# A change to a kernel

A Trainium2 kernel in Tile. Each change is traced through the code before it is run; then its result is given, and at the end why.

## The inputs

From the reference program:

~~~python
D_MODEL = 1024
BATCH = 1
SEQ = 256
DEPTH = 2
HEAD_DIM = 64
N_HEADS_A = D_MODEL // (2 * HEAD_DIM)
N_HEADS_B = D_MODEL // (2 * HEAD_DIM)
N_HEADS_C = D_MODEL // (2 * HEAD_DIM)
A_WIDTH = N_HEADS_A * HEAD_DIM
B_WIDTH = N_HEADS_B * HEAD_DIM
HYB_IN = 3 * A_WIDTH + 3 * B_WIDTH + N_HEADS_B
DIFF_QK = 2 * N_HEADS_C * HEAD_DIM
DIFF_V = N_HEADS_C * 2 * HEAD_DIM
D_FF = 2816
CONV_WIDTH = 3
ROPE_THETA = 10000.0
DILATED_PATTERNS = ((128, 1), (512, 4), (2048, 16))
BLOCK_Q = 128
NORM_EPS = 1e-6
SUBLN_EPS = 1e-5
N_EVEN = (DEPTH + 1) // 2
N_ODD = DEPTH // 2
CHUNK = 64
Q_BLOCK = 128
EPS = 1e-6
A_HEADS = 8
A_NOPE = 64
A_ROPE = 32
A_VDIM = 64
A_QLORA = 256
A_KVLORA = 128
B_HEADS = 4
B_DIM = 64
POOL_WINDOWS = (2, 4, 8, 16)
POOL_CH = 64
A_WIDTH_2 = A_HEADS * A_VDIM
B_WIDTH_2 = B_HEADS * B_DIM
C_WIDTH = len(POOL_WINDOWS) * POOL_CH
D_MIX = A_WIDTH_2 + B_WIDTH_2 + C_WIDTH
A_IN = A_QLORA + A_KVLORA + A_ROPE
B_IN = 3 * B_WIDTH_2
D_IN = A_IN + B_IN + C_WIDTH
def setup_inputs(seed=0):
    out = dict(first_inputs(seed))
    for name, value in second_inputs(seed + 1).items():
        if name != "x":
            out[name + "_2"] = value
    return out
def setup_inputs(seed=0):
    import zlib
    import numpy as np
    out = dict(_drawn_inputs(seed))
    spreads = {}
    factors = {'q_norm_g_2': 5.3,
     'kv_norm_g_2': 3.049,
     'final_g_2': 21.821,
     'pool_scale_2': 2.824,
     'b_group_2': 15.222}
    for name, (base, spread) in spreads.items():
        noise = np.random.default_rng([zlib.crc32(name.encode()), seed]).standard_normal(out[name].shape)
        drawn = base * np.exp(spread * noise) if base else spread * noise
        out[name] = __import__('jax').numpy.asarray(drawn.astype(out[name].dtype))
    for name, factor in factors.items():
        out[name] = (out[name] * factor).astype(out[name].dtype)
    return out
~~~

## The kernel

This version passes the check below. Parts that the changes do not touch are left out, as marked.

~~~python
import math
from contextlib import ExitStack, contextmanager, nullcontext
import numpy as np
import concourse.bass as bass
import concourse.tile as tile
from concourse import mybir
from concourse._compat import with_exitstack
F32 = mybir.dt.float32
F32R = mybir.dt.float32r
BF = mybir.dt.bfloat16
I32 = mybir.dt.int32
AF = mybir.ActivationFunctionType
OP = mybir.AluOpType
AX = mybir.AxisListType
PSUM = bass.MemoryType.PSUM
P = 128
S = 256
NT = 2
D = 1024
KD = D // P
# ... lines 21 to 34 stand in the diff
    def add(name, a, part=1):
        a = np.asarray(a, f).reshape(P, -1)
        offs[name] = (part, sum(c.shape[1] for c in cols[part]), a.shape[1])
        cols[part].append(a)
    i = np.arange(P)
    add("ident", np.eye(P), 0)
    def by_tile(t):
        return t.reshape(NT, P, -1).transpose(1, 0, 2)
    inv = (f(1.0) / (f(10000.0) ** (np.arange(0, 64, 2, dtype=f) / f(64)))).astype(f)
    ang = (np.arange(S, dtype=f)[:, None] * inv[None, :]).astype(f)
    cos, sin = np.cos(ang).astype(f), np.sin(ang).astype(f)
    cs = np.concatenate([cos, cos], 1)
    sn = np.concatenate([-sin, sin], 1)
# ... lines 48 to 51 left out
    qp, kp = np.arange(S)[:, None], np.arange(S)[None, :]
    dlt = qp - kp
    cnt = (dlt <= 128).astype(int) + (dlt % 4 == 0) + (dlt % 16 == 0)
    cnt = np.where(dlt >= 0, cnt, 0)
    lm = np.where(cnt > 0, np.log(np.maximum(cnt, 1)), NEG).astype(f)
    add("maskA", np.concatenate([lm[:P, :P], lm[P:, :]], 1))
    def diag(m):
        return np.concatenate([m, np.zeros((P, P)), m], 1)
    add("causal", diag(np.where(i[None, :] <= i[:, None], 0.0, NEG)))
    tri = (i[:, None] <= i[None, :]).astype(f)
    add("ntri", -np.concatenate([tri, np.ones((P, P), f)], 1))
    sel = np.zeros((P, 8), f)
# ... lines 64 to 66 left out
    inv = (f(10000.0) ** (-np.arange(0, 32, 2, dtype=f) / f(32))).astype(f)
    ang = (np.arange(S, dtype=f)[:, None] * inv[None, :]).astype(f)
    cos, sin = np.cos(ang).astype(f), np.sin(ang).astype(f)
    cs = np.concatenate([cos, cos], 1)
    sn = np.concatenate([-sin, sin], 1)
    sc = f(96.0 ** -0.5)
    add("ropeq", np.tile(np.concatenate([cs, -sn], 1).T * sc, (2, 1)), 2)
    add("cosk2", by_tile(cs), 2)
    add("sink2", by_tile(sn), 2)
    add("chunk", diag(np.where(i[None, :] // 64 <= i[:, None] // 64, 0.0, NEG)), 2)
    add("strictT", np.where(i[:, None] < i[None, :], 0.0, NEG), 4)
    add("below", i[:, None] < i[None, :], 4)
    add("nge", -(i[:, None] >= i[None, :]).astype(f), 2)
    pool = np.zeros((4, S, S), f)
    for g, w in enumerate((2, 4, 8, 16)):
        for t in range(S):
            lo = max(0, t - w + 1)
            pool[g, lo:t + 1, t] = f(1.0) / f(min(t + 1, w))
# ... lines 85 to 90 stand in the diff
_GAINS = ["ffn_norm", "norm1_g_2", "norm2_g_2", "final_norm", "q_norm_g_2", "kv_norm_g_2", "pool_scale_2", "diff_subln"]
def halves(qkT):
    return [(qkT[s, 0, :], qkT[s, 1, :]) for s in (slice(0, 64), slice(64, 128))]
class Net:
    def __init__(self, ctx, tc, a, out):
        self.tc, self.nc, self.a, self.out = tc, tc.nc, a, out
        nc = self.nc
        pool = lambda name, bufs=1, **kw: ctx.enter_context(tc.tile_pool(name=name, bufs=bufs, **kw))
        self.cp = pool("consts")
        self.acc = pool("acc", 4, space=PSUM)
        self.ps = pool("ps", 2, space=PSUM)
        self.sm = pool("small", 2)
        self.h = self.cp.tile([P, NT, D], F32, name="h")
# ... lines 104 to 107 left out
        for tt in range(NT):
# ... lines 109 to 112 left out
        self.mw, self.ready = [], []
        self.feed = lambda: None
    def load_gains(self, names, eng=None):
        nc = self.nc
        views = [self.a[n] if len(self.a[n].shape) > 1 else self.a[n].rearrange("(o n) -> o n", o=1) for n in names]
        m = sum(v.shape[0] * v.shape[1] // P for v in views)
        t = self.cp.tile([P, m], F32, name="gains%d" % len(names))
        with self.pool("rows") as pl:
            rows = pl.tile([m, P], F32, name="rows")
            c = 0
            for name, v in zip(names, views):
                n = v.shape[1] // P
                (eng or nc.sync).dma_start(rows[c:c + v.shape[0] * n], v.rearrange("l (k p) -> (l k) p", p=P))
                for l in range(v.shape[0]):
                    self.gains[name, l] = t[:, c:c + n]
                    c += n
            pt = self.ps.tile([P, m], F32, name="pb")
# ... lines 130 to 133 left out
    def load_const(self, part, pool, **kw):
        self.const[part] = pool.tile(list(_CONST[part].shape), F32, name="const%d" % part, **kw)
        self.nc.sync.dma_start(self.const[part], self.a["consts%d" % part])
    def c(self, name):
        part, o, n = _OFF[name]
        return self.const[part][:, o:o + n]
    def pool(self, name, bufs=1, side="left"):
        return self.tc.tile_pool(name=name, bufs=bufs, side=side, reuse_waits="tile")
# ... lines 142 to 157 left out
    def masks(self):
# ... lines 159 to 164 left out
        self.identb, self.onesb, self.none = mk("identb", BF), mk("onesb", BF), self.cp.tile([P, 1], F32, name="none")
# ... lines 166 to 183 left out
    def weights(self, srcs, shape, t=None):
        if t is None:
            t = self.wp.tile([P, 2048], F32, name="x")
        v = t[:, :int(np.prod(shape))].rearrange("p (a b) -> p a b", a=shape[0])
        c = 0
        for src in srcs:
            self.nc.sync.dma_start(v[:, :, c:c + src.shape[2]], src)
            c += src.shape[2]
        return v
# ... lines 193 to 197 left out
        for dst, of in parts or [(v, lambda t: t)]:
# ... lines 199 to 201 left out
    def split_w(self, srcs, shape, n=1, eng=None):
# ... lines 203 to 207 left out
        of = w.rearrange("p a b -> p (a b)")
# ... lines 209 to 249 left out
        for hf in range(2):
# ... lines 251 to 258 left out
    def prep_T(self, pool, g, bufs=2):
# ... lines 260 to 271 left out
    def big(self, pl, bufs=2):
# ... lines 273 to 278 left out
        ps = [self.acc.tile([P, 512], F32, name="acc") for _ in range(NT)]
# ... lines 280 to 300 left out
        ps = [[self.acc.tile([P, 512], F32, name="acc") for _ in range(2)] for _ in range(NT)]
# ... lines 302 to 316 left out
        for hf in range(2):
# ... lines 318 to 320 left out
    def rope(self, x, d, tt, kind, r):
        nc = self.nc
        _, nh, w = x.shape
# ... lines 324 to 336 left out
        pt = self.ps.tile([P, 2, S], F32, name="pb")
# ... lines 338 to 353 left out
        for tt, (c0, c1) in enumerate(((0, 128), (128, 384))):
# ... lines 355 to 363 left out
        for tt, (c0, c1) in enumerate(((0, 128), (128, 384))):
# ... lines 365 to 368 left out
        pt = self.ps.tile([P, 384], F32, name="pb")
# ... lines 370 to 374 left out
    def pv_pair(self, pTs, v, hi, lo):
        nc = self.nc
        po = self.ps.tile([P, S], F32, name="pb")
# ... lines 378 to 385 left out
    def hybrid(self):
        nc, a = self.nc, self.a
        w = a["hyb_w_in"][0]
        with self.pool("hyb") as pl:
# ... lines 390 to 393 left out
            first = self.proj_chunk(nT, w, [(0, 512)])
# ... lines 395 to 397 left out
            rs = self.stats()
# ... lines 399 to 405 left out
            sl = lambda hp: slice(hp * P, hp * P + P)
# ... lines 407 to 416 left out
            mask = self.c("maskA")
# ... lines 418 to 441 left out
            pc = self.ps.tile([P, S], F32, name="pb")
# ... lines 443 to 452 left out
            mask = self.c("causal")
# ... lines 454 to 469 left out
    def diff(self):
# ... lines 471 to 473 left out
        with self.pool("diff") as pl:
# ... lines 475 to 478 left out
            with self.behind():
                rs = self.stats()
# ... lines 481 to 495 left out
            mask = self.c("causal")
# ... lines 497 to 515 left out
    def diff_heads(self, pl, q, k, v, mask, nlam, gs, g, oT, finish):
        nc = self.nc
        o = pl.tile([P, NT, 2, P], F32, name="o", bufs=2)
        ps = []
# ... lines 520 to 532 left out
        for hh in range(2):
            c = slice(hh * P, hh * P + P)
            pT = self.probs_T(ps[hh])
            po = self.ps.tile([P, NT, P], F32, name="pb")
# ... lines 537 to 543 left out
        nc.vector.tensor_reduce(ss, sq, axis=AX.X, op=OP.add)
        r = self.rstd(ss.rearrange("p t h -> p (t h)"), P, 1e-5, "rsd")
        r = r.rearrange("p (t h) -> p t h", t=NT)
        for tt in range(NT):
            nc.vector.tensor_tensor(o[:, tt], o[:, tt], r[:, tt, :, None].to_broadcast([P, 2, P]), OP.mult)
        def finish():
            pt = self.ps.tile([P, 2, S], F32, name="pb")
# ... lines 551 to 556 left out
    def ffn(self, l):
        nc, a = self.nc, self.a
        wu, wd = a["ffn_w_up"][l], a["ffn_w_down"][l]
        NF = FF // P
        NG = NF // 2
        with self.pool("ffn", 2) as pl:
            cw = pl.tile([4 * NF, P], F32, name="cw", bufs=1)
# ... lines 564 to 567 left out
            with self.behind():
                rs = self.stats()
            rB = self.row_of(rs, pl)
            rB = rB.to_broadcast([P, 2, S])
            pt = self.ps.tile([P, 4 * NF], F32, name="pb")
            nc.tensor.transpose(pt, cw, self.ident[0:4 * NF, 0:4 * NF])
            cv = pl.tile([P, 4, NF], F32, name="cv", bufs=1)
            nc.vector.tensor_copy(cv.rearrange("p j f -> p (j f)"), pt)
            po = [[self.acc.tile([P, 512], F32, name="acc") for _ in range(2)] for _ in range(NT)]
            def up(g):
                with self.behind(nT_split) if g == 1 else nullcontext():
                    ws = [self.split_w([wu[:, o + g * 256:o + g * 256 + 256].rearrange("(k p) n -> p k n", p=P)],
                                       (KD, 256), 2 if g == 0 else 1, nc.gpsimd if g == 0 and o else None) for o in (0, FF)]
                pg = self.ps.tile([P, 2, S], F32, name="pa")
                pu = self.ps.tile([P, 2, S], F32, name="pb")
# ... lines 583 to 593 left out
                for f in range(2):
                    sc = lambda j: cv[:, j, 2 * g + f:2 * g + f + 1]
# ... lines 596 to 607 left out
            def down(g, hid):
                wh, wl = self.split_w([wd[g * 256:g * 256 + 256, :].rearrange("(k p) n -> p k n", p=P)], (2, D))
                for hf in range(2):
                    for tt in range(NT):
                        for f in range(2):
                            t = slice(tt * P, tt * P + P)
                            n = slice(hf * 512, hf * 512 + 512)
                            self.mm3(po[tt][hf], (hid[0][:, f, t], hid[1][:, f, t]), (wh[:, f, n], wl[:, f, n]),
                                     start=g == 0 and f == 0, stop=g == NG - 1 and f == 1)
            prev = None
            for g in range(NG):
                hid = up(g)
                if prev is not None:
# ... lines 621 to 623 left out
            self.residual(po)
    def mixer2(self, l):
        nc, a = self.nc, self.a
        w = a["w_in_2"][l]
        with self.pool("hring2", 2) as self.hp, self.pool("mixT") as pt, \
# ... lines 629 to 632 left out
            if l == 0:
                g1 = self.g01
            v = self.mw.pop(0)
            self.ready = [self.split(v[:, k:k + 2]) for k in (0, 2)]
            with self.behind() if l == 0 else nullcontext():
                nT = self.prep_T(pt, g1, 1)
                rs = self.stats()
            if l == 0:
                with self.tc.issue_after(self.lo.ins):
# ... lines 642 to 648 stand in the diff
                rs = r3
            rB = self.row_of(rs, pl)
            gq, gkv, gp = self.g("q_norm_g_2", l), self.g("kv_norm_g_2", l), self.g("pool_scale_2", l)
            pw = pl.tile([P, 2, P], F32, name="pw")
            nc.gpsimd.memset(pw, 0.0)
            for r in range(2):
                nc.scalar.dma_start(pw[r * 64:r * 64 + 64, :, r * 64:r * 64 + 64],
                                    a["pool_w_2"][l].rearrange("(g r) c d -> r c g d", r=2)[r])
            ps = self.proj_chunk(nT, w, [(0, 416)], 2)
            kr = pl.tile([P, NT, 2, 64], F32, name="kr")
            cn = pl.tile([P, NT, 384], F32, name="cn")
            for tt in range(NT):
                ss = self.sm.tile([P, 2], F32, name="ss2")
                for j, (c0, c1) in enumerate(((0, 256), (256, 384))):
                    nc.scalar.activation(cn[:, tt, c0:c1], ps[tt][:, c0:c1], AF.Square, scale=rs[:, tt:tt + 1],
                                         accum_out=ss[:, j:j + 1])
                r = self.rstd(ss, [256, 128], EPS, "rs2")
                for j, (c0, c1) in enumerate(((0, 256), (256, 384))):
                    nc.vector.tensor_scalar(cn[:, tt, c0:c1], ps[tt][:, c0:c1], rs[:, tt:tt + 1], r[:, j:j + 1],
                                            op0=OP.mult, op1=OP.mult)
                self.rope(ps[tt][:, None, 384:416], kr[:, tt, 0:1, 0:32], tt, "k2", rs[:, tt:tt + 1])
# ... lines 670 to 673 left out
            for j, scale in ((0, 0.125), (1, 1.0)):
                po = self.acc.tile([P, 2, S], F32, name="acc")
                wj = self.mw.pop(0)
                for hp in range(2):
                    wh, wl = self.split(wj[:, :, hp * P:hp * P + P])
                    for k in range(KD):
                        self.mm3(po[:, hp, :], (wh[:, k, :], wl[:, k, :]), (nT[0][:, k, :], nT[1][:, k, :]),
                                 start=k == 0, stop=k == KD - 1)
                self.feed()
                t = pl.tile([P, 2, S], F32, name="qkb%d" % j)
                nc.vector.scalar_tensor_tensor(t, po, scale, rB.to_broadcast([P, 2, S]), op0=OP.mult, op1=OP.mult)
                qkb.append(t)
            cT = pl.tile([P, 2, 3, S], F32R, name="cT")
            cT = [cT[:, j] for j in range(2)]
            pq = self.ps.tile([P, 2, S], F32, name="pb")
            pk = self.ps.tile([P, 2, S], F32, name="pb")
            for tt in range(NT):
                t = slice(tt * P, tt * P + P)
                for k in range(3):
                    nc.tensor.transpose(pq[:, k, t] if k < 2 else pk[:, 0, t], cn[:, tt, k * P:(k + 1) * P],
                                        self.ident)
                nc.tensor.transpose(pk[:, 1, t], kr[:, tt].rearrange("p a b -> p (a b)"), self.ident)
            for k in range(3):
                self.split_act(cT[0][:, k, :], cT[1][:, k, :], pq[:, k, :] if k < 2 else pk[:, 0, :],
# ... lines 698 to 709 left out
            for hp in range(4):
# ... lines 711 to 717 left out
                po = self.ps.tile([P, 2, S], F32, name="pa")
                for part in range(2):
                    for k in range(2):
                        c = 512 * k + 256 * part + P * (hp % 2)
                        x = [t[:, c:c + P] for t in uq]
                        self.mm3(po[:, part, :], x, (cT[0][:, k, :], cT[1][:, k, :]), start=k == 0, stop=k == 1)
                for s, r in ((lo, 0), (hi, 1)):
                    nc.scalar.activation(Q[s, hp, r, :], po[s, 0, :], AF.Copy, scale=96.0 ** -0.5)
                    nc.vector.tensor_tensor(Q[s, hp, 1 - r, :], po[s, 1, :], rope[s, :], OP.mult)
            v = pl.tile([P, NT, 512], F32, name="v2")
            wk = self.split(self.mw.pop(0), 1024, [
                (lambda t: t.rearrange("p (a h c) -> p a h c", a=2, h=8),
                 lambda t: t[:, 0].rearrange("p (h a c) -> p a h c", a=2, h=8))])
            self.feed()
            ck = [t[:, 2, :] for t in cT]
            for j in range(2):
                po = self.acc.tile([P, 2, S], F32, name="acc")
                for i in range(2):
                    h = 4 * j + 2 * i
                    self.mm3(po[:, i, :], [t[:, 64 * h:64 * h + P] for t in wk], ck, start=True, stop=True)
                nc.scalar.activation(K[lo, 2 * j:2 * j + 2, 0, :], po[lo], AF.Copy)
                nc.vector.tensor_copy(K[hi, 2 * j:2 * j + 2, 1, :], po[hi])
            for tt in range(NT):
                po = self.acc.tile([P, 512], F32, name="acc")
                self.mm3(po, [t[:, tt * P:tt * P + P] for t in ck], [t[:, 512:] for t in wk], start=True,
                         stop=True)
                nc.scalar.activation(v[:, tt, :], po, AF.Copy)
            mask = self.c("chunk")
            self.spool = self.acc
            latent = lambda hp: [self.probs(sc, mask) for sc in self.scores([(Q[:, hp, r], K[:, hp, r]) for r in range(2)])]
            first = latent(0), stick0
            vb, u = (pl.tile([P, NT, 256], F32, name=name) for name in ("vb2", "u2"))
            ps = self.proj_chunk(nT, w, [(928, 512)], 2)
            for tt in range(NT):
                nc.scalar.activation(vb[:, tt, :], ps[tt][:, 0:256], AF.Copy, scale=rs[:, tt:tt + 1])
                nc.scalar.activation(u[:, tt, :], ps[tt][:, 256:512], AF.Copy, scale=rs[:, tt:tt + 1])
            oT = self.big(pt, 1)
            for hp, stick in ((0, 0), (1, 1), (2, None), (3, None)):
                pTs = latent(hp) if hp else first[0]
                self.pv_pair(pTs, v[:, :, hp * P:hp * P + P], oT[0][:, hp, :], oT[1][:, hp, :])
                if stick is not None:
                    pTs = self.stick_pair(stick, qkb) if stick else first[1]
                    c = 4 + stick
                    self.pv_pair(pTs, vb[:, :, stick * P:stick * P + P], oT[0][:, c, :], oT[1][:, c, :])
            self.spool = None
            self.pooling(pl, pw, u, gp, oT)
            self.out_proj(oT, None, 1)
        self.feed = lambda: None
    def mixer_weights(self, l):
        a = self.a
        rows = lambda w, k0, k, c0, c1: w[k0 * P:(k0 + k) * P, c0:c1].rearrange("(k p) n -> p k n", p=P)
        w, wo = a["w_in_2"][l], a["w_out_2"][l]
        ws = ([rows(w, k0, 4, 0, 416) for k0 in (0, 4)] + [rows(w, 0, KD, c, c + 256) for c in (416, 672)] +
# ... lines 771 to 799 stand in the diff
        for tt in range(NT):
            nc.tensor.matmul(pr[:, tt * P:(tt + 1) * P], rs[:, tt:tt + 1].to_broadcast([P, P]), self.ident,
                             start=True, stop=True)
        rB = pool.tile([P, 1, S], F32, name="rB", bufs=1)
        nc.vector.tensor_copy(rB[:, 0, :], pr)
        return rB
    def stick_pair(self, hp, qkb):
        nc = self.nc
        below, nge = self.belowb, self.c("nge")
        pTs = []
        for r in range(2):
            s = slice(r * 64, r * 64 + 64)
# ... lines 812 to 816 left out
            e = self.wk.tile([P, 384], F32, name="p", bufs=4)
# ... lines 818 to 821 left out
            for c0 in (0, 256):
                nc.vector.tensor_tensor(e[:, c0:c0 + P], e[:, c0:c0 + P], below, OP.mult)
            nc.tensor.matmul(z, nge, e, start=False, stop=True, skip_group_check=True)
            nc.tensor.matmul(z[:, 128:256], self.none.to_broadcast([P, P]), e[:, 256:384], start=False, stop=True, skip_group_check=True)
            for c0 in (0, 256):
                nc.tensor.matmul(z[:, c0:c0 + P], self.identb, self.strictb, start=False, stop=True,
                                 skip_group_check=True)
            aT = self.wk.tile([P, 384], F32, name="pT", bufs=4)
            nc.scalar.activation(aT, z, AF.Exp)
            pTs.append(aT)
        return pTs
    def pooling(self, pl, pw, u, gp, oT):
        nc = self.nc
        self.load_const(3, pl, tag="cT")
        pm = self.c("pool").rearrange("p (g n) -> p g n", g=4)
        for hp in range(2):
            po = self.ps.tile([P, S], F32, name="pb")
            for r in range(2):
                g = 2 * hp + r
                nc.tensor.matmul(po[r * 64:r * 64 + 64, :], u[:, 0, g * 64:g * 64 + 64], pm[:, g, 0:256],
                                 start=True, stop=True)
            for r in range(2):
                g = 2 * hp + r
                nc.tensor.matmul(po[r * 64:r * 64 + 64, 128:256], u[:, 1, g * 64:g * 64 + 64], pm[:, g, 256:384],
                                 start=False, stop=True, skip_group_check=True)
            dT = self.wk.tile([P, 384], F32, name="dT", tag="p", bufs=4)[:, :S]
            nc.vector.tensor_copy(dT, po)
            py = self.ps.tile([P, S], F32, name="pb")
            nc.tensor.matmul(py, pw[:, hp, :], dT, start=True, stop=True)
            self.split_act(oT[0][:, 6 + hp, :], oT[1][:, 6 + hp, :], py, scale=gp[:, hp:hp + 1])
    def first_max(self, x, pl, name):
# ... lines 853 to 855 left out
        oh, m = t[:, :, 0:8], t[:, :, 8:10]
# ... lines 857 to 863 left out
    def load_router(self, l):
        nc, a = self.nc, self.a
        wr = self.c2.tile([P, KD, 36], F32, name="wr")
# ... lines 867 to 869 left out
        nc.sync.dma_start(br[:, 0:32], a["b_expert_2"][l:l + 1].to_broadcast([P, 32]))
        nc.sync.dma_start(br[:, 32:36], a["b_group_2"][l:l + 1].to_broadcast([P, 4]))
        gp = self.c2.tile([P, KD], F32, name="gp", bufs=2)
        nc.sync.dma_start(gp, a["norm2_g_2"][l].rearrange("(p k) -> p k", k=KD))
        nc.gpsimd.tensor_tensor(wr, wr, self.g("norm2_g_2", l)[:, :, None].to_broadcast([P, KD, 36]), OP.mult)
        self.router = wr, br, gp
    def moe(self, l):
        nc, tc, a = self.nc, self.tc, self.a
        with self.pool("xb", XB, side="right") as xb, self.pool("moeh") as ph, \
                self.pool("moe") as pl:
            self.free += [xb] * XB
            wr, br, gp = self.router
            lg = pl.tile([P, NT, 40], F32, name="lg", tag="lg")
            nc.gpsimd.memset(lg, NEG)
            hT = pl.tile([P, KD, S], F32, name="hT", tag="xg", bufs=2)
            for j in range(KD // 2):
                pt = self.ps.tile([P, 2, S], F32, name="pb")
# ... lines 887 to 890 left out
                if j % 2:
                    nc.vector.tensor_copy(hT[:, 2 * j:2 * j + 2, :], pt)
                else:
                    nc.scalar.activation(hT[:, 2 * j:2 * j + 2, :], pt, AF.Copy)
            pr = [self.ps.tile([P, 36], F32, name="pa") for _ in range(NT)]
            for k in range(KD):
                for tt in range(NT):
                    nc.tensor.matmul(pr[tt], hT[:, k, tt * P:tt * P + P], wr[:, k, :], start=k == 0, stop=k == KD - 1)
            rs = self.stats()
            for tt in range(NT):
                nc.vector.scalar_tensor_tensor(lg[:, tt, 0:36], pr[tt], rs[:, tt:tt + 1], br, op0=OP.mult, op1=OP.add)
            x = lg.rearrange("p t (r e) -> p (t r) e", e=8)
            oh1, m1 = self.first_max(x, pl, "m1")
            rest = pl.tile([P, NT * 5, 8], F32, name="rest", tag="rest")
            nc.vector.scalar_tensor_tensor(rest, oh1, NEG, x, op0=OP.mult, op1=OP.add)
            oh2, m2 = self.first_max(rest, pl, "m2")
            rows = lambda v: v.rearrange("p (t r) e -> p t r e", t=NT)
            grid = lambda v: v[:, :, :, None].to_broadcast([P, NT, 4, 8])
            one, two = rows(oh1)[:, :, 0:4, :], rows(oh2)[:, :, 0:4, :]
            ohg = rows(oh1)[:, :, 4, 0:4]
            both = pl.tile([P, NT, 4, 8], F32, name="both")
# ... lines 912 to 923 stand in the diff
                for tt in range(NT):
                    hv = self.h[:, tt, :].rearrange("p (q k) -> p k q", k=KD)
                    nc.scalar.activation(nh[:, tt], hv, AF.Copy)
                    nc.gpsimd.tensor_tensor(nl[:, tt], hv, nh[:, tt].bitcast(F32), OP.subtract)
            eg = pl.tile([P, NT, 4], F32, name="eg")
            mg = m1.rearrange("p (t r) -> p t r", t=NT)[:, :, 4:5]
            nc.vector.tensor_tensor(eg, lg[:, :, 32:36], mg.to_broadcast([P, NT, 4]), OP.subtract)
            nc.scalar.activation(eg, eg, AF.Exp)
            sv = pl.tile([P, 2, NT], F32, name="sv")
            nc.vector.tensor_reduce(sv[:, 0, :], eg, axis=AX.X, op=OP.add)
            nc.vector.reciprocal(sv[:, 1, :], sv[:, 0, :])
            nc.vector.tensor_tensor(sv[:, 1, :], sv[:, 1, :], rs, OP.mult)
            ew = pl.tile([P, 4, NT * 5], F32, name="ew")
            nc.vector.tensor_tensor(ew[:, 0], m2, m1, OP.subtract)
            nc.scalar.activation(ew[:, 1], ew[:, 0], AF.Exp)
            nc.vector.tensor_scalar(ew[:, 2], ew[:, 1], 1.0, None, op0=OP.add)
            nc.vector.reciprocal(ew[:, 3], ew[:, 2])
            w1, w2, p2 = (ew[:, j].rearrange("p (t r) -> p t r", t=NT)[:, :, 0:4] for j in (3, 0, 1))
# ... lines 942 to 976 stand in the diff
                self.residual(py)
    def most_tokens(self, pl, slot):
        nc = self.nc
        m = pl.tile([P, 1], F32, name="mt")
        nc.vector.tensor_reduce(m, slot, axis=AX.XY, op=OP.max)
        pt = self.ps.tile([1, P], F32, name="pb")
# ... lines 983 to 993 stand in the diff
        for k in range(KD):
            pt = self.ps.tile([P, S], F32, name="pb")
            for tt in range(NT):
                nc.tensor.transpose(pt[:, tt * P:(tt + 1) * P], xn[:, tt, k, :], self.ident)
            nc.vector.tensor_scalar(nT[:, k, :], pt, gp[:, k:k + 1], None, op0=OP.mult)
        wgd = a["w_gate_2"][l].rearrange("g e (p k) f -> p (g e) k f", k=KD)
        wud = a["w_up_2"][l].rearrange("g e (p k) f -> p (g e) k f", k=KD)
        wdd = a["w_down_2"][l].rearrange("g e (k p) n -> p (g e) k n", p=P)
        with tc.For_i(0, NE, 1) as e:
            ce = pl.tile([P, NT], F32, name="ce")
            nc.vector.tensor_copy(ce, co[:, :, bass.ds(e, 1)])
            gu = [self.ps.tile([P, 2, 256], F32, name="pa") for _ in range(NT)]
            for k in range(KD):
                w = pl.tile([P, 2, 256], F32, name="wo", tag="yh", bufs=2)
                nc.sync.dma_start(w[:, 0], wgd[:, bass.ds(e, 1), k])
                nc.sync.dma_start(w[:, 1], wud[:, bass.ds(e, 1), k])
                for tt in range(NT):
                    nc.tensor.matmul(gu[tt], nT[:, k, tt * P:tt * P + P], w, start=k == 0, stop=k == KD - 1)
            hT = []
            for tt in range(NT):
                hid = pl.tile([P, 256], F32, name="hid", bufs=2)
                nc.scalar.activation(hid, gu[tt][:, 0, :], AF.Silu, scale=rs[:, tt:tt + 1])
                nc.vector.scalar_tensor_tensor(hid, hid, ce[:, tt:tt + 1], gu[tt][:, 1, :], op0=OP.mult, op1=OP.mult)
                hT.append([self.hid_T(pl, hid[:, f * P:f * P + P]) for f in range(2)])
            for hf in range(2):
                n = slice(hf * 512, hf * 512 + 512)
                pd = [self.ps.tile([P, 512], F32, name="pa") for _ in range(NT)]
                for f in range(2):
                    w = pl.tile([P, 512], F32, name="wo", tag="yh", bufs=2)
                    nc.sync.dma_start(w, wdd[:, bass.ds(e, 1), f, n])
                    for tt in range(NT):
                        nc.tensor.matmul(pd[tt], hT[tt][f], w, start=f == 0, stop=f == 1)
                for tt in range(NT):
                    nc.vector.tensor_tensor(self.h[:, tt, n], self.h[:, tt, n], pd[tt], OP.add)
    def hid_T(self, pl, hid):
        nc = self.nc
        pt = self.ps.tile([P, P], F32, name="pb")
        nc.tensor.transpose(pt, hid, self.ident)
# ... lines 1032 to 1047 stand in the diff
                        nc.tensor.matmul(pg[:, k, :], x[:, tt, k0 + k, :], oh[:, tt], start=tt == 0 and j == 0,
                                         stop=tt == 1 and j == 1)
            nc.scalar.activation(xg[:, k0, :], pg[:, 0, :], AF.Copy, scale=gp[:, k0:k0 + 1])
            nc.vector.tensor_scalar(xg[:, k0 + 1, :], pg[:, 1, :], gp[:, k0 + 1:k0 + 2], None, op0=OP.mult)
        return oh, xg
# ... lines 1053 to 1095 stand in the diff
            fs = slice(f * P, f * P + P)
            hid = pl.tile([P, P], F32, name="hid", bufs=2)
            self.silu = nc.scalar.activation(hid, gu[:, 0, fs], AF.Silu, scale=cw[:, 1:2])
            nc.vector.scalar_tensor_tensor(hid, hid, cw[:, 0:1], gu[:, 1, fs], op0=OP.mult, op1=OP.mult)
            hT.append(self.hid_T(pl, hid))
        scatter(1)
        ys = []
# ... lines 1103 to 1120 stand in the diff
        self.exp_table()
        with self.pool("fin") as pl:
            gB = self.gB
            ss = self.squares()
            xn = pl.tile([P, NT, D], F32, name="xn")
            for eng, n in ((nc.gpsimd, slice(0, 512)), (nc.vector, slice(512, D))):
                for tt in range(NT):
                    eng.tensor_tensor(xn[:, tt, n], self.h[:, tt, n], gB[:, n], OP.mult)
            rs = self.rstd(ss, D, EPS, "rs")
            y = pl.tile([P, NT, D], F32, name="y")
            nc.vector.tensor_scalar(y[:, 0], xn[:, 0], rs[:, 0:1], None, op0=OP.mult)
            nc.scalar.activation(y[:, 1], xn[:, 1], AF.Copy, scale=rs[:, 1:2])
# ... lines 1133 to 1136 left out
def tile_net(ctx, tc, a, out):
    k = Net(ctx, tc, a, out)
    one = [k.hybrid, lambda: k.ffn(0), k.diff, lambda: k.ffn(1)]
    two = [lambda: k.mixer2(0), lambda: k.moe(0), lambda: k.mixer2(1), lambda: k.moe(1), k.final_norm]
    for block, stages, base in ((k.block1, one, 0), (k.block2, two, 4)):
        with block():
            for i, s in enumerate(stages):
# ... lines 1144 to 1146 left out
        for tt in range(NT):
            k.nc.sync.dma_start(out[0, tt * P:(tt + 1) * P, :], k.h[:, tt])
_INS = ["x", "attn_norm", "ffn_norm", "final_norm", "hyb_w_in", "hyb_b_f", "hyb_w_out", "diff_w_qkv",
# ... lines 1150 to 1152 left out
        "w_down_2", "final_g_2"]
def kernel(**inputs):
# ... lines 1155 to 1158 left out
    inputs = dict(inputs, **{f"consts{i}": c for i, c in enumerate(_CONST)})
    for name in _INS + [*(f"consts{i}" for i in range(len(_CONST)))]:
        v = np.ascontiguousarray(inputs[name])
        arrays[f"in_{name}_dram"] = v
        args[name] = nc.dram_tensor(f"in_{name}_dram", v.shape, mybir.dt.from_np(v.dtype),
                                    kind="ExternalInput").ap()
    out = nc.dram_tensor("out_0_dram", (1, S, D), F32, kind="ExternalOutput").ap()
# ... lines 1166 to 1169 left out
~~~

## The check

Each version is built for the chip and then run in the instruction-level simulator with its race detector on. The run must end, and the outputs must be finite and agree with the reference within bounds. A version can fail by a data race, a semaphore race, a deadlock, NaN or inf, wrong values, a read of memory that it has not written, or a refusal by the build. The simulator fills memory that was never written with NaN and refuses most reads of bytes that still belong to an earlier tile. Tile gives a tile its slot at its first write; tiles of one tag take their slots in the order in which the code first writes them, while other ready work may be reordered; a deadlock over slots is found when the kernel is built.

## Change 1, to the kernel above

~~~diff
--- before.py
+++ after.py
@@ -21,14 +21,15 @@
 FF = 2816
 NEG = -1e30
 EPS = 1e-6
-CAP = 64
-LIMIT = CAP
-XH = 7
-XA = 8
-XB = 4
+CAP = 32
+XH = 2
+XA = 3
+XB = 1
 SCRATCH = 1024
 BIG = 3e38
 NE = 32
+NP = 11
+XW = 6144
 def _const_table():
     f = np.float32
     cols, offs = ([], [], [], [], []), {}
@@ -85,6 +86,8 @@
             pool[g, t, t] -= f(1.0)
     add("pool", np.concatenate([pool[:, :P, :], pool[:, P:, P:]], 2).transpose(1, 0, 2), 3)
     add("slots", np.tile(np.arange(1, CAP + 1), (P, 1)), 2)
+    add("quad", i[:, None] // CAP == np.arange(4)[None, :], 2)
+    add("third", np.tile(np.arange(3), (P, NP)), 2)
     add("down8", np.tile(8.0 - np.arange(8), (P, 1)), 2)
     return [np.concatenate(c, 1) for c in cols], offs
 _CONST, _OFF = _const_table()
@@ -642,7 +645,6 @@
                     for tt in range(NT):
                         nc.vector.scalar_tensor_tensor(self.h[:, tt, :], self.h[:, tt, :], rs[:, tt:tt + 1], self.gB,
                                                        op0=OP.mult, op1=OP.mult)
-                self.feed()
                 r2 = self.stats()
                 r3 = self.sm.tile([P, NT], F32, name="r3")
                 nc.vector.tensor_tensor(r3, rs, r2, OP.mult)
@@ -771,29 +773,34 @@
               [rows(a["w_uq_2"][l], 0, 2, 0, 768)] + [rows(a["w_ukv_2"][l], 0, 1, 0, 1024)] +
               [rows(w, k0, 4, 928, 1440) for k0 in (0, 4)] + [rows(wo, k0, 2, 0, D) for k0 in range(0, KD, 2)])
         self.mw = []
-        for j, v in enumerate(ws):
-            if l == 0 and j == 2:
-                self.gB = self.row_gains("final_norm")
-            self.mw.append(self.weights([v], v.shape[1:], self.place()))
-        free = XH + XA - len(ws) - (l == 0)
+        for j in range(0, len(ws), 3):
+            t, c = self.place(), 0
+            for v in ws[j:j + 3]:
+                n = v.shape[1] * v.shape[2]
+                self.mw.append(self.weights([v], v.shape[1:], t[:, c:c + n]))
+                c += n
+                if l == 0 and len(self.mw) == 4:
+                    self.gB = self.row_gains("final_norm", t[:, XW - D:XW])
+        free = XH + XA - len(ws) // 3
         self.prefetch(l, 0, free)
-        fed = iter(range(free, XH + XA))
+        fed = iter(range(1, len(ws) + 1))
+        more = iter(range(free, XH + XA))
         def feed():
-            self.done(1)
-            for n in [next(fed, None)]:
-                if n is not None:
-                    self.piece(l, n)
+            if next(fed) % 3 == 0:
+                self.done(1)
+                for n in [next(more, None)]:
+                    if n is not None:
+                        self.piece(l, n)
         self.feed = feed
     def place(self):
         self.taken.append(self.free.pop(0))
-        return self.taken[-1].tile([P, 2048], F32, name="x")
+        return self.taken[-1].tile([P, XW], F32, name="x")
     def done(self, n):
         self.free += self.taken[:n]
         del self.taken[:n]
-    def row_gains(self, name):
-        t = self.place()
-        self.nc.sync.dma_start(t[:, 0:D], self.a[name].rearrange("(o n) -> o n", o=1).to_broadcast([P, D]))
-        return t[:, 0:D]
+    def row_gains(self, name, t):
+        self.nc.sync.dma_start(t, self.a[name].rearrange("(o n) -> o n", o=1).to_broadcast([P, D]))
+        return t
     def row_of(self, rs, pool):
         nc = self.nc
         pr = self.ps.tile([P, S], F32, name="pb")
@@ -912,12 +919,40 @@
             nc.vector.tensor_tensor(both, one, two, OP.add)
             mask = pl.tile([P, NT, NE], BF, name="mask")
             nc.vector.tensor_tensor(mask.rearrange("p t (r e) -> p t r e", r=4), both, grid(ohg), OP.mult)
-            pk = self.ps.tile([P, NT, NE], F32, name="pb")
+            pk = self.ps.tile([P, 3, NE], F32, name="pb")
             nc.tensor.matmul(pk[:, 0, :], self.belowb, mask[:, 0, :], start=True, stop=True)
             nc.tensor.matmul(pk[:, 1, :], self.onesb, mask[:, 0, :], start=True, stop=False)
             nc.tensor.matmul(pk[:, 1, :], self.belowb, mask[:, 1, :], start=False, stop=True)
-            slot = pl.tile([P, NT, NE], F32, name="slot")
-            nc.vector.scalar_tensor_tensor(slot, pk, 1.0, mask, op0=OP.add, op1=OP.mult)
+            nc.tensor.matmul(pk[:, 2, :], self.onesb, mask[:, 0, :], start=True, stop=False)
+            nc.tensor.matmul(pk[:, 2, :], self.onesb, mask[:, 1, :], start=False, stop=True)
+            slot, over, v, u = (pl.tile([P, NT, 3 * NP], F32, name=name) for name in ("slot", "over", "second", "u"))
+            nc.gpsimd.memset(slot[:, :, NE:], 0.0)
+            nc.vector.scalar_tensor_tensor(slot[:, :, 0:NE], pk[:, 0:2], 1.0, mask, op0=OP.add, op1=OP.mult)
+            thirds = lambda t: t.rearrange("p t (j r) -> p t j r", r=3)
+            eq = pl.tile([P, NP, 3], F32, name="eq")
+            nc.gpsimd.memset(eq[:, NP - 1], 1.0)
+            c3 = pl.tile([P, 2, NP - 1, 3], F32, name="c3")
+            third = self.c("third").rearrange("p (j r) -> p j r", r=3)
+            nc.vector.scalar_tensor_tensor(c3[:, 0], third[:, 0:NP - 1], -0.25,
+                                           pk[:, 2, 0:NE - 2].rearrange("p (j r) -> p j r", r=3), op0=OP.mult, op1=OP.add)
+            top = pl.tile([P, 2, NP - 1], F32, name="top")
+            nc.vector.tensor_reduce(top[:, 0], c3[:, 0], axis=AX.X, op=OP.max)
+            nc.vector.tensor_tensor(eq[:, 0:NP - 1], c3[:, 0], top[:, 0, :, None].to_broadcast([P, NP - 1, 3]),
+                                    OP.is_equal)
+            eqB = eq[:, None].to_broadcast([P, NT, NP, 3])
+            nc.vector.tensor_scalar(over, slot, -float(CAP), 0.0, op0=OP.add, op1=OP.max)
+            nc.vector.tensor_tensor(thirds(v), thirds(over), eqB, OP.mult)
+            s4 = pl.tile([P, NT, NP, 4], F32, name="s4")
+            def by_pass(dst, first, second):
+                nc.gpsimd.tensor_copy(dst[:, :, :, 1:4], thirds(first))
+                nc.vector.tensor_reduce(dst[:, :, 0:NP - 1, 0], thirds(second)[:, :, 0:NP - 1], axis=AX.X, op=OP.add)
+                nc.vector.tensor_copy(dst[:, :, NP - 1, 0:4:3], second[:, :, NE - 2:NE])
+            by_pass(s4, slot, v)
+            nc.vector.tensor_tensor(c3[:, 1], eq[:, 0:NP - 1], third[:, 0:NP - 1], OP.mult)
+            nc.vector.tensor_reduce(top[:, 1], c3[:, 1], axis=AX.X, op=OP.add)
+            most = pl.tile([1, NP - 1], I32, name="most")
+            nc.vector.tensor_copy(most, top[0:1, 1])
+            _, most = nc.values_load_multi_w_load_instructions(most, engines=[mybir.EngineType.PE], min_val=0, max_val=2)
             nh = ph.tile([P, NT, KD, P], F32R, name="nh")
             nl = ph.tile([P, NT, KD, P], F32R, name="nl")
             with tc.issue_after(self.exp.ins):
@@ -942,35 +977,40 @@
             nc.vector.tensor_tensor(w1, w1, ohg, OP.mult)
             nc.vector.tensor_tensor(w1, w1, sv[:, 1, :, None].to_broadcast([P, NT, 4]), OP.mult)
             nc.vector.tensor_tensor(w2, w1, p2, OP.mult)
-            comb = pl.tile([P, NT, NE], F32, name="comb", tag="lg")
-            cv = comb.rearrange("p t (r e) -> p t r e", r=4)
+            comb = pl.tile([P, NT, 3 * NP], F32, name="comb", tag="lg")
+            nc.gpsimd.memset(comb[:, :, NE:], 0.0)
+            cv = comb[:, :, 0:NE].rearrange("p t (r e) -> p t r e", r=4)
             nc.vector.tensor_tensor(cv, one, grid(w1), OP.mult)
             nc.vector.tensor_tensor(both, two, grid(w2), OP.mult)
             nc.vector.tensor_tensor(cv, cv, both, OP.add)
-            idc = pl.tile([P, NT, 194], F32R, name="idc")
+            nc.vector.tensor_tensor(u, over, v, OP.subtract)
+            nc.vector.scalar_tensor_tensor(u, v, -float(CAP), u, op0=OP.add, op1=OP.max)
+            c4 = pl.tile([P, NT, NP, 4], F32, name="c4")
+            nc.vector.tensor_tensor(thirds(v), thirds(comb), eqB, OP.mult)
+            by_pass(c4, comb, v)
+            idc = pl.tile([P, NT, P + 8 * NP + 2], F32R, name="idc")
             for tt in range(NT):
                 nc.gpsimd.tensor_copy(idc[:, tt, 0:P], self.ident)
-            for src, c0, c1 in ((comb, P, 160), (rs[:, :, None], 192, 193)):
-                n = c1 - c0
-                nc.gpsimd.tensor_copy(idc[:, :, c0:c1], src)
-                nc.gpsimd.tensor_tensor(idc[:, :, c1:c1 + n], src, idc[:, :, c0:c1].bitcast(F32), OP.subtract)
+            for src, c0, n in ((c4.rearrange("p t j c -> p t (j c)"), P, 4 * NP), (rs[:, :, None], P + 8 * NP, 1)):
+                nc.gpsimd.tensor_copy(idc[:, :, c0:c0 + n], src)
+                nc.gpsimd.tensor_tensor(idc[:, :, c0 + n:c0 + 2 * n], src, idc[:, :, c0:c0 + n].bitcast(F32), OP.subtract)
             py = [[self.acc.tile([P, 512], F32, name="acc") for _ in range(2)] for _ in range(NT)]
             scatter = lambda hf: None
-            for pair in range(NE // 2):
-                if pair % 2 == 0:
-                    oh, xg = self.gather(pl, slot, 2 * pair, nh, nl, gp)
-                scatter = self.expert_pair(pl, l, pair, oh, xg, idc, py, scatter)
-                if pair == 4 and l == 0:
+            for j in range(NP):
+                if j % 2 == 0:
+                    oh, xg = self.gather(pl, s4, j, nh, nl, gp)
+                scatter = self.expert_pass(pl, l, j, oh, xg, idc, py, most[j] if j < NP - 1 else None, scatter)
+                if j == 4 and l == 0:
                     self.load_router(1)
-                if pair == 3:
-                    self.prefetch(l, 0, 6 * (pair + 1) + XH + XA + XB)
-                    with tc.If(self.most_tokens(pl, slot) > LIMIT):
-                        self.overflow(pl, l, slot, comb, rs, nh, nl, gp)
+                if j == 3:
+                    self.prefetch(l, 0, 3 * (j + 1) + XH + XA + XB)
+                    with tc.If(self.most_tokens(pl, u) > 0):
+                        self.overflow(pl, l, u, comb, rs, nh, nl, gp)
             self.free = [place for place in self.free if place is not xb]
             if l == 0:
                 self.mixer_weights(1)
             else:
-                self.gB = self.row_gains("final_g_2")
+                self.gB = self.row_gains("final_g_2", self.place()[:, 0:D])
             scatter(0)
             scatter(1)
             with tc.issue_after(self.lo.ins):
@@ -983,11 +1023,11 @@
         nc.tensor.transpose(pt, m, self.ident)
         mi = pl.tile([1, 1], I32, name="mi")
         nc.vector.tensor_reduce(mi, pt, axis=AX.X, op=OP.max)
-        return nc.values_load(mi, min_val=0, max_val=S)
-    def overflow(self, pl, l, slot, comb, rs, nh, nl, gp):
+        return nc.values_load(mi, min_val=-S, max_val=S)
+    def overflow(self, pl, l, u, comb, rs, nh, nl, gp):
         nc, tc, a = self.nc, self.tc, self.a
-        co = pl.tile([P, NT, NE], F32, name="co", tag="rest")
-        nc.vector.scalar_tensor_tensor(co, slot, float(LIMIT), comb, op0=OP.is_gt, op1=OP.mult)
+        co = pl.tile([P, NT, 3 * NP], F32, name="co", tag="rest")
+        nc.vector.scalar_tensor_tensor(co, u, 0.0, comb, op0=OP.is_gt, op1=OP.mult)
         nT = pl.tile([P, KD, S], F32, name="n2To", tag="xg", bufs=2)
         xn = pl.tile([P, NT, KD, P], F32, name="xno", tag="xg", bufs=2)
         nc.vector.tensor_tensor(xn, nh.bitcast(F32), nl.bitcast(F32), OP.add)
@@ -1032,16 +1072,18 @@
         t = pl.tile([P, P], F32, name="hidT", bufs=4)
         nc.vector.tensor_copy(t, pt)
         return t
-    def gather(self, pl, slot, e0, nh, nl, gp):
-        nc = self.nc
-        oh = pl.tile([P, NT, 4 * CAP], F32R, name="oh", bufs=2)
-        xg = pl.tile([P, KD, 4 * CAP], F32, name="xg", tag="xg", bufs=2)
-        sl = self.c("slots")[:, None, :].to_broadcast([P, 4, CAP])
+    def gather(self, pl, s4, j0, nh, nl, gp):
+        nc = self.nc
+        m = min(2, NP - j0)
+        oh = pl.tile([P, NT, m * P], F32R, name="oh", bufs=2)
+        xg = pl.tile([P, KD, m * P], F32, name="xg", tag="xg", bufs=2)
+        sl = self.c("slots")[:, None, :].to_broadcast([P, 4 * m, CAP])
         for tt in range(NT):
-            nc.vector.tensor_tensor(oh[:, tt].rearrange("p (e s) -> p e s", e=4), sl,
-                                    slot[:, tt, e0:e0 + 4, None].to_broadcast([P, 4, CAP]), OP.is_equal)
+            row = s4[:, tt, j0:j0 + m].rearrange("p j c -> p (j c)")
+            nc.vector.tensor_tensor(oh[:, tt].rearrange("p (e s) -> p e s", s=CAP), sl,
+                                    row[:, :, None].to_broadcast([P, 4 * m, CAP]), OP.is_equal)
         for k0 in range(0, KD, 2):
-            pg = self.ps.tile([P, 2, 4 * CAP], F32, name="pb")
+            pg = self.ps.tile([P, 2, m * P], F32, name="pb")
             for k in range(2):
                 for j, x in enumerate((nh, nl)):
                     for tt in range(NT):
@@ -1053,43 +1095,52 @@
     def piece(self, l, n):
         if (l, n) not in self.pieces:
             nc, a = self.nc, self.a
-            pair, j = divmod(n, 6)
-            g, e = divmod(2 * pair + (j // 2 if j < 4 else j - 4), 8)
-            t = self.place()
-            if j < 4:
-                v = t.rearrange("p (a k f) -> p a k f", a=2, f=256)
+            j, part = divmod(n, 3)
+            e = slice(3 * j, min(3 * j + 3, NE))
+            m = e.stop - e.start
+            t = self.place()[:, 0:2048 * m]
+            if part < 2:
+                v = t.rearrange("p (e a n) -> p e a n", e=m, a=2)
                 for i, w in enumerate(("w_gate_2", "w_up_2")):
-                    src = a[w][l, g, e].rearrange("(p k) f -> p k f", k=KD)
-                    nc.sync.dma_start(v[:, i], src[:, (j % 2) * 4:(j % 2) * 4 + 4])
+                    src = a[w][l].rearrange("g e (p k) f -> p (g e) (k f)", k=KD)
+                    nc.sync.dma_start(v[:, :, i], src[:, e, part * 1024:part * 1024 + 1024])
+                v = t.rearrange("p (e a k f) -> p e a k f", e=m, a=2, f=256)
             else:
-                v = t.rearrange("p (k n) -> p k n", k=2)
-                nc.sync.dma_start(v, a["w_down_2"][l, g, e].rearrange("(k p) n -> p k n", p=P))
+                v = t.rearrange("p (e k n) -> p e k n", e=m, k=2)
+                src = a["w_down_2"][l].rearrange("g e (k p) n -> p (g e) k n", p=P)
+                for i in range(2):
+                    nc.sync.dma_start(v[:, :, i], src[:, e, i])
             self.pieces[l, n] = v
         return self.pieces[l, n]
     def prefetch(self, l, n0, n1):
         for n in range(n0, n1):
             self.piece(l, n)
-    def expert_pair(self, pl, l, pair, oh, xg, idc, py, scatter):
-        nc = self.nc
-        w = [self.piece(l, 6 * pair + j) for j in range(6)]
-        wg, wd = (w[0:2], w[2:4]), w[4:6]
-        c0 = (pair % 2) * 2 * CAP
-        po = self.ps.tile([P, NT, 194], F32, name="pb")
+    def expert_pass(self, pl, l, j, oh, xg, idc, py, most, scatter):
+        nc = self.nc
+        w = [self.piece(l, 3 * j + i) for i in range(3)]
+        of = (0, 0, 1, 1) if most is None else (None, 0, 1, 2)
+        pick = lambda t, c: t[:, of[c]] if of[c] is not None else t[:, bass.ds(most, 1)]
+        c0 = (j % 2) * P
+        po = self.ps.tile([P, NT, P + 8 * NP + 2], F32, name="pb")
         for tt in range(NT):
             nc.tensor.matmul(po[:, tt, :], oh[:, tt, c0:c0 + P], idc[:, tt, :], start=True, stop=True)
         ohT = pl.tile([P, NT, P], F32R, name="ohT", bufs=2)
         nc.scalar.activation(ohT, po[:, :, 0:P], AF.Copy)
         cw = pl.tile([P, 2], F32, name="cw", bufs=3)
-        for r in range(2):
-            s = slice(r * CAP, r * CAP + CAP)
-            nc.vector.tensor_reduce(cw[s, 0:1], po[s, :, P + 2 * pair + r:192:32], axis=AX.XY, op=OP.add)
-        nc.vector.tensor_reduce(cw[:, 1:2], po[:, :, 192:194], axis=AX.XY, op=OP.add)
+        cq = pl.tile([P, NT, 2, 4], F32, name="cq", bufs=2)
+        for tt in range(NT):
+            row = po[:, tt, P:P + 8 * NP].rearrange("p (w j c) -> p w j c", w=2, j=NP)[:, :, j, :]
+            nc.vector.tensor_tensor(cq[:, tt], row, self.c("quad")[:, None, :].to_broadcast([P, 2, 4]), OP.mult)
+        nc.vector.tensor_reduce(cw[:, 0:1], cq.rearrange("p t w c -> p (t w c)"), axis=AX.X, op=OP.add)
+        nc.vector.tensor_reduce(cw[:, 1:2], po[:, :, P + 8 * NP:], axis=AX.XY, op=OP.add)
         gu = self.ps.tile([P, 2, 256], F32, name="pa")
+        quarter = lambda c: slice(c * CAP, c * CAP + CAP)
         for k in range(KD):
-            for r in range(2):
-                s = slice(r * CAP, r * CAP + CAP)
-                nc.tensor.matmul(gu[s], xg[:, k, c0 + r * CAP:c0 + r * CAP + CAP], wg[r][k // 4][:, :, k % 4, :],
-                                 start=k == 0, stop=k == KD - 1)
+            for c in range(4):
+                s = quarter(c)
+                x = pick(w[k // 4], c)
+                x = x[:, :, k % 4, :] if of[c] is not None else x[:, 0, :, k % 4, :]
+                nc.tensor.matmul(gu[s], xg[:, k, c0 + s.start:c0 + s.stop], x, start=k == 0, stop=k == KD - 1)
         scatter(0)
         hT = []
         for f in range(2):
@@ -1103,18 +1154,19 @@
         for hf in range(2):
             pd = self.ps.tile([P, 512], F32, name="pa")
             for f in range(2):
-                for r in range(2):
-                    s = slice(r * CAP, r * CAP + CAP)
-                    nc.tensor.matmul(pd[s], hT[f][:, s], wd[r][:, f, hf * 512:hf * 512 + 512],
-                                     start=f == 0, stop=f == 1)
+                for c in range(4):
+                    s = quarter(c)
+                    x = pick(w[2], c)
+                    x = x[:, f] if of[c] is not None else x[:, 0, f]
+                    nc.tensor.matmul(pd[s], hT[f][:, s], x[:, hf * 512:hf * 512 + 512], start=f == 0, stop=f == 1)
             ys.append([pl.tile([P, 512], F32R, name="y" + x, bufs=2) for x in "hl"])
             self.split_act(*ys[hf], pd)
-        self.done(6)
+        self.done(3)
         def scatter(hf):
             for tt in range(NT):
-                for j, y in enumerate(ys[hf]):
-                    nc.tensor.matmul(py[tt][hf], ohT[:, tt, :], y, start=pair == 0 and j == 0,
-                                     stop=pair == NE // 2 - 1 and j == 1)
+                for i, y in enumerate(ys[hf]):
+                    nc.tensor.matmul(py[tt][hf], ohT[:, tt, :], y, start=j == 0 and i == 0,
+                                     stop=j == NP - 1 and i == 1)
         return scatter
     def final_norm(self):
         nc = self.nc
~~~

### Trace

1. Hunks in order.
 - Constants: `CAP` 64→32; `XH, XA, XB` 7, 8, 4→2, 3, 1; `NP = 11`; `XW = 6144`; `LIMIT` gone.
 - `_const_table`: `quad` and `third` join part 2.
 - `mixer2`: one `self.feed()` removed.
 - `mixer_weights`, `place`, `row_gains`: three weights per 24 KiB tile; gB becomes a slice.
 - `moe`: counts `pk[:, 2]`, `slot/over/v/u`, `eq`, `c3`, `top`, `s4`, `most` registers on PE.
 - `moe`, later: `c4`, wider `idc`, 11 passes.
 - `most_tokens`, `overflow`: driven by `u`.
 - `gather`, `piece`, `expert_pass`: four 32-row quarters, one expert chosen by register.

2. Mixer packing. The twelve views have 1664, 1664, 2048 | 2048, 1536, 1024 | 2048, 2048, 2048 | 2048, 2048, 2048 columns. The sums are 5376, 4608, 6144 and 6144, all at most 6144. gB is written when `len(self.mw) == 4`, into `t[:, 5120:6144]` of the second tile, whose weights end at 4608. There is no overlap, and the DMA writes it before `mixer2` reads `self.gB`.

3. Does `next(fed)` run out? It yields 1..12. The old l=1 code had 12 weight places followed by three prefetched pieces in `taken`, so exactly 12 calls of `done(1)` were needed for the later `done(6)` to line up. The old l=0 code had 13 places and 13 calls. With the gB call removed, both layers make 12. `done(1)` falls at calls 3, 6, 9 and 12. Call 6 follows the `ukv` split, and call 9 the first output weight. Handing a place on does not itself free bytes: the slot's release depends on every accessor, the gB read included. No StopIteration follows.

4. Places. Five exist in the mixer; four weight tiles plus piece 0 fill them. Calls 3, 6, 9 and 12 place pieces 1..4. In `moe` xb makes six. Pass 0 uses 0, 1, 2, where piece 2 is already placed; pass 1 needs piece 5, which pops xb or a freed place. After pass 3, 12 pieces are done and `prefetch(l, 0, 18)` places 12..17, six places exactly. Pass 10 uses 30..32; all 33 are then done. Removing xb leaves five, enough for `mixer_weights(1)`, or for `self.place()[:, 0:D]` at l=1. `free.pop(0)` never meets an empty list.

5. Is there a queue deadlock at the prefetch? Pieces 15..17 need pass 3's weights released. Their readers, the `pd` matmuls, come before the prefetch in code and need no later DMA. The pending `scatter` reads `ys` and `ohT`, not weights. The overflow's `wo` shares tag `yh` with pass 3's pending y tiles; the scatter matmuls need only tiles already produced and `py`, nothing from inside the `If`, so they are ready work that can go ahead of it. No cycle closes.

6. Space. The x slots fall from 19×8 = 152 KiB to 6×24 = 144 KiB in `moe`; the mixer's 120 KiB is unchanged. New small tiles add roughly 3 KiB, so the total shrinks. `co` is 66 columns in tag `rest` of 80; `comb` is 66 in `lg` of 80. PSUM: `pk` is 384 bytes; `po` is 2×218×4 = 1744 bytes; `pg` at m=2 is 2048. Each fits a bank.

7. Counts. `pk[:, 2]` is a third group in the bank, opened after the first two stopped. The Trainium skill's PSUM page says `first_mm` clears bits and not data, so the finished columns survive. `c3[:, 0] = count - 0.25*r` is exact and tie-free, so `eq` is one-hot per triple; `eq[:, 10]` is memset to 1. Only one PSUM operand enters each Vector instruction.

8. Are all bytes of the 33-wide tiles written? `slot[:, :, 32:]` and `comb[:, :, 32:]` are memset; `over`, `v` and `u` are written whole. `s4[..., 1:4]` comes from `thirds(first)` for all 11 passes; column 0 for passes 0..9 from the reduce. For pass 10 the step-3 copy writes columns 0 and 3 with experts 30 and 31. Every element has a writer, and that copy follows the GpSimd one it overlaps.

9. Routing. Example: slot 40 of a chosen expert gives over = 8, v = 8, first column 40 (no match in 1..32), column 0 equal to 8: one match. Slot 20 gives over 0 and matches its own column. Slot 70 gives v = 38, no match, and u = max(38-32, 0) = 6. Slot 40 of an unchosen expert gives v = 0, u = 8. So `u > 0` marks exactly the unplaced tokens, and `overflow` multiplies comb by that. u is at least 0, inside the new `min_val`. `v` is overwritten by comb×eq only after u has read it; the tracked dependency orders this.

10. Last pass: columns are v30, slot30, slot31, v31, and `of = (0, 0, 1, 1)` gives 30, 30, 31, 31. Other passes use `(None, 0, 1, 2)`, where the register is `sum(eq*third)` in 0..2, identical on all partitions because the ones matmul replicates it. `most` is [1, 10], and `most[j]` is used only for j<10.

11. `idc`: identity 0..127, hi 128..171, lo 172..215, rs 216..217. The view `(w j c)` with w=2, j=11 picks hi and lo of pass j; `quad` keeps column i//32. Summing over t, w, c gives the coefficient for row i. Unmatched rows get 0 in `xg` and `cw`.

12. `piece`: source `(g e)` and `(k f)` merge contiguously; part 0 takes k 0..3, part 1 k 4..7, and `w[k // 4]`, `k % 4` follow. For down, `v[:, :, i]` fills k=0 and 1. With the register, `t[:, bass.ds(most, 1)]` is [P,1,2,4,256], then [P,2,256], 512 moving columns. Each DMA writes every expert in the tile, so dependency on the choice cannot miss a writer.

13. Do four interleaved groups in bank `gu` clear each other? Each writes 32 partitions at 0, 32, 64, 96. By the PSUM page, groups in different quadrants of one bank are independent, and the Trainium skill's TensorE page allows those four output starts. All contract over the same row tile, so these are column tiles, which may share a bank. `pd` is the same. All 128 partitions are written before Silu and `split_act` read them.

14. `gather(10)` has m=1: `oh` [P,2,128], `c0 = 0`, in range. `quad` and `third` lie beside `slots` in part 2, already live here.

15. Forecast: no fault was found. The riskiest new access is the register-selected weight read on PE; it is closed by `min_val=0, max_val=2` with dim size 3 and by `of` using None only for j<10. What remains uncertain is the builder's handling of that register operand and of the ten-value load. A pass is expected.

Verdict before the run: it passes the check (chance of passing: 77 in 100).

### Result

The version passed the check. It also gave the right result on a Trainium2 chip.

## Why change 1 passed

A near version deadlocked:

~~~text
DeadlockException: Deadlock detected!
Tile oh_8133 (needed by I-8135, InstTensorTensor from kernel.py::1083) is waiting for a slot of tag 'oh' (without tag= or offset=, a tile's tag is its name) of pool 'moe' (bufs=2); all of that tag's slots are held by oh_7464, oh_7892.
Tile xno_7655 (needed by I-7651, BassTileConditionalBlock from kernel.py::1007) is waiting for a slot of tag 'xg' of pool 'moe' (bufs=2); only 1 of that tag's slots is held (by xg_7465), but this control-flow block can't start until as many are free as its body uses.
[cut]
~~~

From that version to this one:

~~~diff
--- before.py
+++ after.py
@@ -1001,7 +1001,7 @@
                     oh, xg = self.gather(pl, s4, j, nh, nl, gp)
                 scatter = self.expert_pass(pl, l, j, oh, xg, idc, py, most[j] if j < NP - 1 else None, scatter)
-                if j == 3 and l == 0:
+                if j == 4 and l == 0:
                     self.load_router(1)
-                if j == 2:
+                if j == 3:
                     self.prefetch(l, 0, 3 * (j + 1) + XH + XA + XB)
                     with tc.If(self.most_tokens(pl, u) > 0):
~~~

The easiest break is the overflow block's claim on tag `xg`. `overflow` takes two tiles of it, `n2To` and `xno`, and the tag has `bufs=2`. The message gives the rule: a control-flow block "can't start until as many are free as its body uses". So both slots must be free when the `If` is reached.

`gather` runs only when `j % 2 == 0`, and one `xg` serves two passes. At `j == 3` the second of those passes has already issued its `gu` matmuls, the last readers of `xg`; the pending `scatter` reads only `ohT` and the y tiles. Both slots can therefore come free.

The near version put the block at `j == 2`, between the passes that share `xg_7465`. Pass 3 still had to read it, after the block. Pass 3 could not go first: the `gu` tile that its `xg` matmuls write has tag `pa`, which the block's own `gu` and `pd` tiles also have, and tiles of one tag are first written in code order. This blocking tag is likely; the message does not name it. The message shows `xno_7655` waiting with one slot held by `xg_7465`. `oh_8133` is stuck behind: `oh_7464` is likely the same gather's tile and `oh_7892` the next one's. `load_router` moved too, but no line ties it to the message.

The trace in hindsight. The forecast was right. Step 5 names only the `pd` matmuls as readers of pass 3's weights: the `gu` matmuls read the gate and up pieces, and they too come before the prefetch. Step 5 decided it, yet only in part: it tested weight places and tag `yh` at the overflow block, and never tag `xg`, where two of two slots must be free and where the near version hung. Recounted and agreeing: 12 weights in tiles of 5376, 4608, 6144 and 6144 columns; six places for pieces 12..17; 33 pieces; `po` at 2×218×4 = 1744 bytes; `u` of 0, 0, 6 and 8 for the four slot cases. Step 3's call positions and step 4's starting places rest partly on left-out lines. The run settles step 15's doubt over the register operand and the ten-value load.

To carry over. When a conditional block takes tiles from a tag that an unrolled loop also uses, count the slots still to be read after the block's position by work that cannot go ahead of the block: in this case the block had to stand after the second pass sharing one gathered tile, not between the two.
